# A change to a kernel

A Trainium2 kernel in Tile. Each change is traced through the code before it is run; then its result is given, and at the end why.

## The inputs

From the reference program:

~~~python
D_MODEL = 1024
BATCH = 1
SEQ = 1024
DEPTH = 1
N_MIXERS = 2
N_A_LAYERS = (DEPTH + N_MIXERS - 1) // N_MIXERS
N_B_LAYERS = DEPTH // N_MIXERS
A_HEADS = D_MODEL // 128
A_HEAD_DIM = 128
A_V_DIM = 128
Q_RANK = 256
KV_RANK = 256
IDX_HEADS = 8
IDX_DIM = 64
TOPK_MAX = 256
Q_BLOCK = 128
A_IN = Q_RANK + KV_RANK + IDX_DIM + IDX_HEADS
NUM_BUCKETS = 32
MAX_DISTANCE = 128
G_HEADS = 4
G_KD = D_MODEL // 2
G_VD = D_MODEL
G_DK = G_KD // G_HEADS
G_DV = G_VD // G_HEADS
G_RANK = 16
GATE_TAU = 16.0
CHUNK = 64
B_IN = 2 * G_KD + 2 * G_VD + G_RANK
D_FF = 2816
CONV_WIDTH = 3
EPS = 1e-6
kernel_name = "hybrid_dsa_gla_convffn"
_drawn_inputs = setup_inputs
def setup_inputs(seed: int = 0) -> dict:
    key = jax.random.key(seed)
    ks = iter(jax.random.split(key, 40))
    f32 = jnp.float32
    def w(shape, fan_in):
        return jax.random.normal(next(ks), shape, f32) * fan_in ** -0.5
    def gain(shape):
        return 1.0 + 0.05 * jax.random.normal(next(ks), shape, f32)
    def small(shape, s=0.02):
        return s * jax.random.normal(next(ks), shape, f32)
    nA, nB = N_A_LAYERS, N_B_LAYERS
    return {
        "x": jax.random.normal(next(ks), (BATCH, SEQ, D_MODEL), f32),
        "c": jax.random.normal(next(ks), (BATCH, D_MODEL), f32),
        "rel_bias": small((NUM_BUCKETS, A_HEADS), 0.2),
        "a_w_in": w((nA, D_MODEL, A_IN), D_MODEL),
        "a_g_cq": gain((nA, Q_RANK)),
        "a_g_ckv": gain((nA, KV_RANK)),
        "a_w_uq": w((nA, Q_RANK, A_HEADS * A_HEAD_DIM), Q_RANK),
        "a_w_uk": w((nA, A_HEADS, A_HEAD_DIM, KV_RANK), A_HEAD_DIM),
        "a_w_uv": w((nA, A_HEADS, KV_RANK, A_V_DIM), KV_RANK),
        "a_w_qi": w((nA, Q_RANK, IDX_HEADS * IDX_DIM), Q_RANK),
        "a_w_o": w((nA, A_HEADS * A_V_DIM, D_MODEL), A_HEADS * A_V_DIM),
        "b_w_in": w((nB, D_MODEL, B_IN), D_MODEL),
        "b_w_g2": w((nB, G_RANK, G_KD), G_RANK),
        "b_b_g": small((nB, G_KD)),
        "b_g_norm": gain((nB, G_VD)),
        "b_w_o": w((nB, G_VD, D_MODEL), G_VD),
        "ada_w": w((DEPTH, D_MODEL, 6 * D_MODEL), D_MODEL),
        "ada_b": small((DEPTH, 6 * D_MODEL)),
        "g_mix": gain((DEPTH, D_MODEL)),
        "g_ffn": gain((DEPTH, D_MODEL)),
        "f_w_in": w((DEPTH, D_MODEL, 2 * D_FF), D_MODEL),
        "f_conv_w": w((DEPTH, CONV_WIDTH, D_FF), CONV_WIDTH),
        "f_conv_b": small((DEPTH, D_FF)),
        "f_w_out": w((DEPTH, D_FF, D_MODEL), D_FF),
        "g_final": gain((D_MODEL,)),
    }
def setup_inputs(seed=0):
    import zlib
    import numpy as np
    out = dict(_drawn_inputs(seed))
    spreads = {}
    factors = {'rel_bias': 4.442, 'a_g_cq': 4.461, 'a_g_ckv': 3.092, 'g_mix': 3.35, 'f_conv_b': 6.658}
    for name, (base, spread) in spreads.items():
        noise = np.random.default_rng([zlib.crc32(name.encode()), seed]).standard_normal(out[name].shape)
        drawn = base * np.exp(spread * noise) if base else spread * noise
        out[name] = __import__('jax').numpy.asarray(drawn.astype(out[name].dtype))
    for name, factor in factors.items():
        out[name] = (out[name] * factor).astype(out[name].dtype)
    return out
~~~

## The kernel

This version passes the check below. Parts that the changes do not touch are left out, as marked.

~~~python
import heapq
import math
from contextlib import ExitStack
import numpy as np
import concourse.bass as bass
import concourse.tile as tile
from concourse import mybir
F = mybir.dt.float32
R = mybir.dt.float32r
U = mybir.dt.uint32
BF = mybir.dt.bfloat16
AF = mybir.ActivationFunctionType
OP = mybir.AluOpType
T, D, P = 1024, 1024, 128
NT, KD = T // P, D // P
H, HD, RANK = 8, 128, 256
IH, ID = 8, 64
A_IN = 584
NSEL = 256
DFF = 2816
NF = DFF // P
EPS = 1e-6
MASKED = -1.0e30
# ... lines 24 to 35 stand in the diff
D_LAG = 3
APART = 5
END_DVE = {(1, 0), (1, 1), (3, 0), (3, 1), (5, 0), (5, 1), (7, 1)}
END_LATER = (0.6, 1.9, 0.9, 1.4)
LOAD_AT = (3, 3)
FO_AT = (2, 4, 7)
def body(ctx, tc, a):
    nc = tc.nc
    pe, act, dve, pool = nc.tensor, nc.scalar, nc.vector, nc.gpsimd
    const = ctx.enter_context(tc.tile_pool(name="const", bufs=1))
    big_pool = ctx.enter_context(tc.tile_pool(name="big", bufs=2))
    slots = ctx.enter_context(tc.tile_pool(name="slots", bufs=NSLOT))
# ... lines 48 to 60 stand in the diff
        return const.tile([P, n], dt, name=name, tag=name, bufs=bufs)
    def split(dst_h, dst_l, src, low):
        act.copy(dst_h, src)
        low.tensor_tensor(dst_l, src, dst_h.bitcast(F), op=OP.subtract)
    def three(out, lh, ll, rh, rl, first, last):
        pe.matmul(out, lh, rh, start=first, stop=False)
        pe.matmul(out, lh, rl, start=False, stop=False)
        pe.matmul(out, ll, rh, start=False, stop=last)
    def pipelined(units, order):
        depth = max(lag for _, lag in order)
        for r in range(len(units) + depth):
            for s, lag in order:
                if 0 <= r - lag < len(units):
                    units[r - lag][s]()
    small = const.tile([P, 8 + 48 + 16 + 4 + 22 * 4 + 6 + 8], F, name="small")
    nc.sync.dma_start(small, a["small"])
    c_t = small[:, 0:8]
    adab = small[:, 8:56]
    gmix = small[:, 56:64]
    gffn = small[:, 64:72]
    gcq = small[:, 72:74]
    gckv = small[:, 74:76]
    convw = small[:, 76:142]
    convb = small[:, 142:164]
    zval = small[:, 164:170]
    iota8 = small[:, 170:178]
    ident = const.tile([P, P], F, name="ident")
    nc.sync.dma_start(ident, a["ident"])
    misc, misc_end = slot([P, 1024], F, "misc"), [0]
    def mis(n, dt=F):
        o = misc_end[0]
        misc_end[0] = o + n
        v = misc[:, o:o + n]
        return v if dt == F else v.bitcast(dt)
    tri = mis(P)
    ones = const.tile([P, P], F, name="ones")
    pool.memset(ones, 1.0)
    mhalf = col(1, "mhalf")
    pool.memset(mhalf, -0.5)
    cond = col(8, "cond")
    act.activation(cond, c_t, AF.Silu)
    def ada_load(m, k):
        w = slot([P, 1024], F, f"ada{m}_{k}")
        nc.sync.dma_start(w, a["ada_w"][k * P:(k + 1) * P, m * D:(m + 1) * D])
        return w
    def ada_step(acc, w, k):
        if k == 0:
            dve.tensor_scalar(acc, w, cond[:, 0:1], None, op0=OP.mult)
# ... lines 109 to 115 stand in the diff
        dve.tensor_tensor(out, ps[:, 0:8], adab[:, m * 8:(m + 1) * 8], op=OP.add)
        return out
    def ada_row(acc, m, name):
        row = slot([P, 1024], F, name)
        nc.sync.dma_start(row, bass.AP(tensor=a["ada_b"].tensor, offset=a["ada_b"].offset + m * D,
                                       ap=[[0, P], [1, D]]))
        ps = bank2("adar")
        for j in range(2):
            pe.matmul(ps[:, j * 512:(j + 1) * 512], ones, acc[:, j * 512:(j + 1) * 512], start=True, stop=True)
        dve.tensor_tensor(row, ps, row, op=OP.add)
        return row
    def ada_all(m):
        acc = slot([P, 1024], F, f"acc{m}")
        for k in range(KD):
            ada_step(acc, ada_load(m, k), k)
        return acc
    ada = {}
    def ada_piece(m, k):
        if k == 0:
            ada[m] = slot([P, 1024], F, f"acc{m}")
        ada_step(ada[m], ada_load(m, k), k)
    def rstd(ss, n, width, name):
        t = cyc(width, name, 4)
        dve.tensor_scalar(t, ss, 1.0 / n, EPS, op0=OP.mult, op1=OP.add)
        r = cyc(width, name + "r", 4)
        pool.tensor_tensor(r, t, mhalf.to_broadcast([P, width]), op=OP.pow)
        return r
    def bc(cols):
        return cols[:, :, None].to_broadcast([P, cols.shape[-1], P])
    def norm(src):
        ss = cyc(1, "ss", 4)
        xn = slot([P, 1024], F, "xn")
        act.activation(xn, src, AF.Square, accum_out=ss)
# ... lines 149 to 162 stand in the diff
        nc.sync.dma_start(x_in[t], a["x"][t * P:(t + 1) * P, :])
    def to_ht(t):
        ps = bank2("xt")
        for k in range(KD):
            pe.transpose(ps[:, k * P:(k + 1) * P], xns[t][:, k * P:(k + 1) * P], ident)
        hts[t] = slot([P, KD, P], R, "h_h"), slot([P, KD, P], R, "h_l")
        split(*hts[t], ps.rearrange("p (k t) -> p k t", k=KD), dve)
    load_x(0)
    load_x(1)
    acc_sc = slot([P, 1024], F, "acc1")
    ada_w = [ada_load(1, k) for k in range(KD)]
    win = [slot([P, A_IN], F, f"win{k}") for k in range(KD)]
    for k in range(KD):
        nc.sync.dma_start(win[k], a["a_w_in"][k * P:(k + 1) * P, :])
    nc.sync.dma_start(tri, a["tri"])
    load_x(2)
    load_x(3)
    xns[0] = norm(x_in[0])
    xns[1] = norm(x_in[1])
    to_ht(0)
    to_ht(1)
    for k in range(KD):
        ada_step(acc_sc, ada_w[k], k)
    sc_m = ada_cols(acc_sc, 1, "sc_m")
    a_m = col(8, "a_m")
    dve.scalar_tensor_tensor(a_m, sc_m, 1.0, gmix, op0=OP.add, op1=OP.mult)
    win_h = big([P, KD, A_IN], R, "win_h")
    win_l = big([P, KD, A_IN], R, "win_l")
    for k in range(KD):
        act.activation(win_h[:, k], win[k], AF.Copy, scale=a_m[:, k:k + 1])
        dve.scalar_tensor_tensor(win_l[:, k], win[k], a_m[:, k:k + 1], win_h[:, k].bitcast(F),
                                 op0=OP.mult, op1=OP.subtract)
    acc_sh = slot([P, 1024], F, "acc0")
    sh_row = slot([P, A_IN], F, "shrow")
    def shift_row():
        sh_m = ada_cols(acc_sh, 0, "sh_m")
        part = slot([P, A_IN], F, "part")
        for k in range(KD):
# ... lines 201 to 206 left out
        ps = bank2("shr")
# ... lines 208 to 211 left out
    cq_h, cq_l, ck_h, ck_l = {}, {}, {}, {}
    ki_h = slot([P, 1024], R, "kih")
    ki_l = slot([P, 1024], R, "kil")
    w_abs = mis(NT * IH).rearrange("p (t h) -> p t h", t=NT)
    w_sgn = mis(NT * IH).rearrange("p (t h) -> p t h", t=NT)
    c_w = (IH ** -0.5) * (ID ** -0.5)
    ps_a, cn_a = {}, {}
    def a_mm(t):
        h_h, h_l = hts[t]
        ps_a[t] = ps = bank2("win")
        for o0, c0, n in ((0, 0, 256), (512, 256, 328)):
            for k in range(KD):
                three(ps[:, o0:o0 + n], h_h[:, k], h_l[:, k], win_h[:, k, c0:c0 + n], win_l[:, k, c0:c0 + n],
                      k == 0, k == KD - 1)
    raws = {}
    def a_raw(t):
        ps = ps_a[t]
# ... lines 229 to 235 left out
    def a_norm(t):
# ... lines 237 to 243 left out
        rs = rstd(ss, RANK, 2, "rc")
# ... lines 245 to 253 left out
    def a_ct(t):
        cn = cn_a[t]
        hf, o = divmod(t, 4)
# ... lines 257 to 259 left out
        pt = bank2("ct")
# ... lines 261 to 266 left out
        sl = slice(o * P, (o + 1) * P)
# ... lines 268 to 272 left out
    def load_w2(src, c0, name):
        w = slot([P, 2, 512], F, name)
        nc.sync.dma_start(w, src.rearrange("(k p) n -> p k n", p=P)[:, :, c0:c0 + 512])
        wh = slot([P, 2, 512], R, name + "h")
        wl = slot([P, 2, 512], R, name + "l")
        split(wh, wl, w, pool)
        return wh, wl
    w_now = {}
    def prep(key):
        name, g = key
        w_now[key] = load_w2(a[name], g * 512, f"{name}{g}")
    wq = []
    def early():
        wq.extend(load_w2(a["a_w_qi"], 0, "wqi"))
        prep(("w_uv", 0))
        prep(("w_uv", 1))
    ada_w0 = [ada_load(0, k) for k in range(KD)]
    for t in range(4, NT):
        load_x(t)
    def a_in(t):
        if t < NT:
            xns[t] = norm(x_in[t])
    a_in(2)
    a_in(3)
    a_mm(0)
    to_ht(2)
    a_mm(1)
    a_raw(0)
    to_ht(3)
    for k in range(KD // 2):
        ada_step(acc_sh, ada_w0[k], k)
    a_in(4)
    a_mm(2)
    a_raw(1)
    to_ht(4)
    for k in range(KD // 2, KD):
        ada_step(acc_sh, ada_w0[k], k)
    a_in(5)
    a_mm(3)
    a_raw(2)
    part = shift_row()
    to_ht(5)
    a_in(6)
    a_mm(4)
    a_raw(3)
    shift_row2(part)
    to_ht(6)
    a_in(7)
    a_norm(0)
    a_mm(5)
    a_norm(1)
    to_ht(7)
# ... lines 325 to 327 left out
    a_mm(6)
# ... lines 329 to 334 left out
    a_mm(7)
    a_ct(3)
    a_norm(5)
    a_raw(6)
    kt = big([P, H, T], F, "kt")
    vv = big([P, NT, H * HD], F, "vv")
# ... lines 341 to 389 stand in the diff
                three(o, wq_h[:, k, j * P:(j + 1) * P], wq_l[:, k, j * P:(j + 1) * P],
                      cq_h[hf][:, k, t0:], cq_l[hf][:, k, t0:], k == 0, k == 1)
            v = slice(hf * 512 + t0, hf * 512 + 512)
            act.copy(ta[0:64, v], o[0:64])
# ... lines 394 to 399 stand in the diff
    a_raw(7)
    a_ct(5)
    run_fill()
    a_norm(7)
    run_fill()
    a_ct(6)
# ... lines 406 to 441 stand in the diff
        cand = mis(m, U)
        stepb = mis(m, U)
        cnt = mis(m)
        room = mis(m)
        eq = slot([P, 1024], F, "eq")
        cum = slot([P, 1024], F, "cum")
        def count(op, lim):
            for i, t in enumerate(tiles):
                n = (t + 1) * P
                s = lim if isinstance(lim, float) else lim[:, i:i + 1]
                dve.tensor_scalar(eq[:, :n], score[t][:, :n], s, 0.0, op0=op, op1=OP.add,
                                  accum_out=cnt[:, i:i + 1])
        count(OP.is_ge, 0.0)
        dve.tensor_scalar(b.bitcast(I32), cnt, float(NSEL), -1.0, op0=OP.is_ge, op1=OP.add)
        for bit in range(30, -1, -1):
            dve.tensor_scalar(cand, b, 1 << bit, None, op0=OP.bitwise_xor)
            count(OP.is_ge, cand.bitcast(F))
# ... lines 459 to 461 left out
        count(OP.is_gt, lim)
        dve.tensor_scalar(room, cnt, -1.0, float(NSEL), op0=OP.mult, op1=OP.add)
        for i, t in enumerate(tiles):
            n = (t + 1) * P
            sc = score[t][:, :n]
            dve.tensor_scalar(eq[:, :n], sc, lim[:, i:i + 1], None, op0=OP.is_equal)
            dve.tensor_tensor_scan(cum[:, :n], eq[:, :n], eq[:, :n], 0.0, op0=OP.add, op1=OP.bypass)
            dve.scalar_tensor_tensor(eq[:, :n], cum[:, :n], room[:, i:i + 1], eq[:, :n],
# ... lines 470 to 477 stand in the diff
        for i, t in enumerate(tiles):
            bn = mis(6)
            dve.bn_stats(bn, score[t][:, :256])
            dve.bn_aggr(mv[:, i], bn)
        sd = mis(m)
        pool.tensor_scalar(sd, mv[:, :, 1], 1e-30, None, op0=OP.add)
        pool.tensor_tensor(sd, sd, half.to_broadcast([P, m]), op=OP.pow)
        pt = mis(2 * m).rearrange("p (two m) -> p two m", two=2)
        lo = mis(2 * m).rearrange("p (two m) -> p two m", two=2)
        hi = mis(2 * m).rearrange("p (two m) -> p two m", two=2)
        thr, cnt = pt[:, 0], pt[:, 1]
        t1 = mis(m)
        nthr = mis(m)
        t2 = mis(m)
        mge = mis(m, U)
        mlt = mis(m, U)
# ... lines 494 to 501 left out
        def count(out, share=False):
            if share:
                dve.tensor_scalar(nthr, thr, -1.0, None, op0=OP.mult)
                for i, t in enumerate(tiles):
                    if t in ON_ACT:
                        n = (t + 1) * P
                        jk = slot([P, 1024], F, "jk")
                        act.activation(jk[:, :n], score[t][:, :n], AF.Sign, bias=nthr[:, i:i + 1],
                                       accum_out=out[:, i:i + 1])
            for i, t in enumerate(tiles):
                n = (t + 1) * P
                if not (share and t in ON_ACT):
                    dve.tensor_scalar(junks[i % 2][:, :n], score[t][:, :n], thr[:, i:i + 1], 0.0, op0=OP.is_ge, op1=OP.add,
                                      accum_out=out[:, i:i + 1])
                    yield
            if share:
                for i, t in enumerate(tiles):
                    if t in ON_ACT:
                        n = (t + 1) * P
                        dve.tensor_scalar(out[:, i:i + 1], out[:, i:i + 1], 0.5, n / 2.0, op0=OP.mult, op1=OP.add)
# ... lines 522 to 551 left out
        best = mis(8 * m).rearrange("p (m e) -> p m e", e=8)
        for i, t in enumerate(tiles):
            n = (t + 1) * P
            pen = slot([P, 1024], F, "pen")
            act.activation(pen[:, :n], score[t][:, :n], AF.Relu, scale=steep[:, i:i + 1], bias=t2[:, i:i + 1])
            dve.scalar_tensor_tensor(pen[:, :n], score[t][:, :n], sg[:, i:i + 1], pen[:, :n],
# ... lines 558 to 560 left out
        j8s = [mis(8), mis(8)]
        for i in range(m):
            j8 = j8s[i % 2]
            dve.scalar_tensor_tensor(j8, iota8, rank[:, i:i + 1], best[:, i], op0=OP.is_equal, op1=OP.mult,
                                     accum_out=thr[:, i:i + 1])
        dve.tensor_tensor(thr, thr, sg, op=OP.mult)
        yield from count(cnt)
        bad = mis(m)
# ... lines 569 to 577 stand in the diff
            exact(tiles, thr)
        for i, t in enumerate(tiles):
            n = (t + 1) * P
            dve.tensor_scalar(score[t][:, :n], score[t][:, :n], thr[:, i:i + 1], MASKED, op0=OP.is_lt, op1=OP.mult)
    half = col(1, "half")
# ... lines 583 to 606 stand in the diff
        if t < 2:
            if t == 1:
                pool.tensor_copy(mn[:, :, :P], nb[:, :, :P])
            j0 = 0 if t == 0 else P
            pool.tensor_tensor(mn[:, :, j0:j0 + P], nb[:, :, P:], tri[:, None, :].to_broadcast([P, 4, P]), op=OP.add)
# ... lines 612 to 671 stand in the diff
        far = n - nn
        st = {}
        def qk():
            pl = bank2("l")
            for c0 in range(0, n, 512):
                w = min(512, n - c0)
                pe.matmul(pl[:, c0:c0 + w], qt[h][:, t * P:(t + 1) * P], kt[:, h, c0:c0 + w], start=True, stop=True)
            mn = mns[t, h // 4][:, h % 4]
            lg = slot([P, 1024], F, "lg")
            st["lg"] = lg
            mx = cyc(2, "mx", 4)
            dve.tensor_tensor_reduce(out=lg[:, far:n], in0=pl[:, far:n], in1=mn[:, :nn], scale=-1.0, scalar=3.0e38,
                                     op0=OP.add, op1=OP.min, accum_out=mx[:, 0:1])
            m = mx[:, 0:1]
            if far:
                dve.tensor_tensor_reduce(out=lg[:, :far], in0=pl[:, :far], in1=score[t][:, :far], scale=-1.0,
                                         scalar=mx[:, 0:1], op0=OP.add, op1=OP.min, accum_out=mx[:, 1:2])
                m = mx[:, 1:2]
            if h == 0:
                rsum_t[t] = cyc(H, "rsum", 4)
            act.activation(lg[:, :n], lg[:, :n], AF.Exp, bias=m, scale=-1.0, accum_out=rsum_t[t][:, h:h + 1])
        def tr():
            lg = st["lg"]
            pt = bank2("pt")
            for k in range(t + 1):
                pe.transpose(pt[:, k * P:(k + 1) * P], lg[:, k * P:(k + 1) * P], ident)
# ... lines 698 to 717 stand in the diff
    def prep_wo(gt_m):
        k = len(wo)
        w = slot([P, 1024], F, f"wo{k}")
        nc.sync.dma_start(w, a["w_o"][k * P:(k + 1) * P, :])
        pool.tensor_tensor(w, w, gt_m, op=OP.mult)
        wh = slot([P, 1024], R, f"woh{k}")
        wl = slot([P, 1024], R, f"wol{k}")
        split(wh, wl, w, pool)
        wo.append((wh, wl))
    side = {}
    def at(r, f):
        side.setdefault(r, []).append(f)
    r = ADA_AT
    for m, nm in ((2, "gt_m"), (3, "sh_f"), (4, "sc_f"), (5, "gt_f")):
        for k in range(KD):
            at(int(r), lambda m=m, k=k: ada_piece(m, k))
            r += ADA_STEP
        done = ada_row if m in (2, 5) else ada_cols
        at(int(r) + 3, lambda m=m, nm=nm, done=done: ada.__setitem__(nm, done(ada[m], m, nm)))
    for r in WO_AT:
        at(r, lambda: prep_wo(ada["gt_m"]))
    for t in range(NT):
# ... lines 740 to 749 stand in the diff
    dve.scalar_tensor_tensor(a_f, ada["sc_f"], 1.0, gffn, op0=OP.add, op1=OP.mult)
    ada["a_f"] = a_f
    sh_f = ada["sh_f"]
    x1 = {}
# ... lines 754 to 759 left out
    def w0(t):
        if t == 0:
            load_xr(0)
        if t + 1 < NT:
            load_xr(t + 1)
        pt = bank2("ot")
        for k in range(KD):
            pe.transpose(pt[:, k * P:(k + 1) * P], o_sb[t][:, k], ident)
# ... lines 768 to 773 left out
        ps = bank2("wo")
# ... lines 775 to 787 left out
    def w2a(t, halves):
        hf, o = divmod(t, 4)
        hm[t] = g = slot([P, KD, P], F, f"hm{t}")
        for k in range(KD):
            pe.transpose(halves[k // 4][:, k % 4], xn1[t][:, k * P:(k + 1) * P], ident)
        for i in range(2):
            ks = slice(4 * i, 4 * i + 4)
            dve.tensor_tensor(g[:, ks], halves[i], bc(ada["a_f"][:, ks]), op=OP.mult)
        dve.tensor_tensor(g, g, bc(sh_f), op=OP.add)
    def w2b(t):
        hf, o = divmod(t, 4)
        g = hm[t]
        plain, other = ("b11", "s4") if hf == 0 else ("b22", "s3")
        sl = slice(o * P, (o + 1) * P)
# ... lines 802 to 808 left out
        pool.tensor_tensor(plo, base, ph.bitcast(F), op=OP.subtract)
        pool.tensor_tensor(olo, diff, oh.bitcast(F), op=OP.subtract)
# ... lines 811 to 826 left out
    def prep_sum(c, i):
        b0, b1, op, _ = prods[i]
# ... lines 829 to 845 left out
    def prep_down(c):
        w = fo[c][0]
        wh = slot([P, 1024], R, f"foh{c}")
        wl = slot([P, 1024], R, f"fol{c}")
        split(wh, wl, w, pool)
        fo[c] = wh, wl
    ut, vt, st, gs, bank_of = {}, {}, {}, {}, {}
    def bank(name):
        return banks.tile([P, 512], F, name=name, tag="bk")
    def product(c, i):
        bank_of[c, i] = ps = bank(f"m{i}")
        w = pair[c, i]
        rh, rl = comb[prods[i][3]][:2]
# ... lines 859 to 861 left out
    def after(c, i):
# ... lines 863 to 889 left out
        elif i == 6:
            v = vt[c]
            dve.tensor_tensor(v[:, hi_t], m, v[:, hi_t], op=OP.add)
            def gate():
# ... lines 894 to 897 left out
                def low():
# ... lines 899 to 904 left out
        ps = bank("dn")
# ... lines 906 to 920 left out
    def square(t, j):
        if j == 0:
            fin[t] = slot([P, 1024], F, "y"), slot([P, 1024], F, "sq"), cyc(2, "ss2", 4), cyc(2, "rc", 4), cyc(2, "rcr", 4)
        y, sq, ss, m, _ = fin[t]
# ... lines 925 to 928 left out
    def finish(t):
        y, _, ss, m, rs = fin[t]
        pool.tensor_scalar(m[:, 0:1], ss[:, 0:1], ss[:, 1:2], EPS, op0=OP.add, op1=OP.add)
        pool.tensor_tensor(rs[:, 0:1], m[:, 0:1], mhalf, op=OP.pow)
        def scale():
            whole = t < NT - 1
            for js in [slice(0, D)] if whole else [slice(0, 512), slice(512, D)]:
                if (t, js.stop // 512 - 1) in END_DVE:
                    dve.scalar_tensor_tensor(y[:, js], x1[t][:, js], rs[:, 0:1], gfin[:, js], op0=OP.mult, op1=OP.mult)
                else:
                    act.activation(y[:, js], y[:, js], AF.Copy, scale=rs[:, 0:1])
                (nc.sync if whole or js.start else nc.scalar).dma_start(a["out"][t * P:(t + 1) * P, js], y[:, js])
        later(END_LATER[2 + t % 2], scale)
    comb_big(("b11", "s4"))
    comb_big(("b22", "s3"))
    for r in range(NT):
        w0(r)
        if r == NT - 2:
            load_up(0, 1)
        if r == NT - 1:
            ring = slot([P, 2, 4, P], F, "ring")
            prep_split(0, 0)
            prep_sum(0, 1)
            prep_split(0, 1)
# ... lines 953 to 960 stand in the diff
    banks = ctx.enter_context(tc.tile_pool(name="banks", bufs=8, space=bass.MemoryType.PSUM))
    def two_banks():
        return [bank("xt").rearrange("p (k t) -> p k t", k=4) for _ in range(2)]
    sums = {}
    terms = {"s1": (0, 4), "s7": (4, 4), "s6": (0, 0)}
    def sum_tile(nm, o):
        if o == 0:
            sums[nm] = [slot([P, 2, 512], F, f"{nm}s{i}") for i in range(2)]
        sl = slice(o * P, (o + 1) * P)
        x, y = terms[nm]
        for i in range(2):
            dve.tensor_tensor(sums[nm][i][:, :, sl], hm[o][:, x + 2 * i:x + 2 * i + 2],
                              hm[4 + o][:, y + 2 * i:y + 2 * i + 2], op=OP.add)
    def sum_split(nm):
        h, lo = [], []
        for i in range(2):
            h.append(slot([P, 2, 512], R, f"{nm}h{i}"))
# ... lines 978 to 1029 left out
    plan.sort(key=lambda e: e[:2])
    def run_plan(now):
        while plan and plan[0][0] <= now:
            _, _, f, arg = plan.pop(0)
            f(*arg)
    def steps(p):
# ... lines 1036 to 1048 left out
    for p, (c, i) in enumerate(seq):
# ... lines 1050 to 1052 left out
        want = (7 * (c - 1) + i - D_LAG + 1) * 16 // 7
        if c == NF - 1:
            want = min(want, (NF - 2) * 2 * NT)
# ... lines 1056 to 1060 left out
    nc.sync.dma_start(gfin, bass.AP(tensor=a["g_final"].tensor, offset=a["g_final"].offset, ap=[[0, P], [1, D]]))
# ... lines 1062 to 1067 left out
    for t in range(NT):
# ... lines 1069 to 1073 left out
    while events:
        clock[0] = max(clock[0], events[0][0])
        heapq.heappop(events)[2]()
def _constants():
    dist = 255 - np.arange(384)
    n = np.maximum(dist, 0)
    ratio = np.log(np.maximum(n, 1).astype(np.float32) / np.float32(16)) / np.float32(math.log(8.0))
    large = np.minimum(16 + (ratio * 16).astype(np.int32), 31)
    bucket = np.where(n < 16, n, large)
    hot = (np.arange(32)[:, None] == bucket[None, :]).astype(np.float32)
    hot[31] -= 1.0
    tri = np.where(np.arange(P)[None, :] > np.arange(P)[:, None], MASKED, 0.0).astype(np.float32)
    return {"ident": np.eye(P, dtype=np.float32), "tri": tri, "onehot": hot, "dens": _quantiles()[1],
            "order": (-1.2e-38 * (1 + np.arange(T))).astype(np.float32)}
def _quantiles():
    n = (np.arange(2, NT)[None, :] * P + np.arange(P)[:, None] + 1).astype(np.float64)
    lo, hi = np.full(n.shape, -6.0), np.full(n.shape, 6.0)
    erf = np.vectorize(math.erf)
    for _ in range(50):
        mid = (lo + hi) / 2
        above = 0.5 * (1 - erf(mid / math.sqrt(2.0))) * n > NSEL
        lo, hi = np.where(above, mid, lo), np.where(above, hi, mid)
    d = n * np.exp(-lo * lo / 2) / math.sqrt(2 * math.pi)
    return lo.astype(np.float32), d.astype(np.float32)
def _arrays(i):
    c = np.ascontiguousarray
    def cols(v, n):
        return v.reshape(n, P).T
    small = np.concatenate([
        cols(i["c"][0], 8), cols(i["ada_b"][0], 48), cols(i["g_mix"][0], 8), cols(i["g_ffn"][0], 8),
        cols(i["a_g_cq"][0], 2), cols(i["a_g_ckv"][0], 2),
        cols(i["f_conv_w"][0].reshape(-1), 3 * NF), cols(i["f_conv_b"][0], NF), _quantiles()[0],
        np.tile(np.arange(8, dtype=np.float32), (P, 1))], axis=1)
    arrays = {
        "x": i["x"][0], "small": small, "ada_w": i["ada_w"][0], "ada_b": i["ada_b"][0],
        "rel_bias": i["rel_bias"], "a_w_in": i["a_w_in"][0], "a_w_qi": i["a_w_qi"][0],
        "w_uq": i["a_w_uq"][0],
        "w_ukt": i["a_w_uk"][0].transpose(2, 0, 1).reshape(RANK, H * HD),
        "w_uv": i["a_w_uv"][0].transpose(1, 0, 2).reshape(RANK, H * HD),
        "w_o": i["a_w_o"][0],
        "f_w_in": i["f_w_in"][0].reshape(KD, P, 2, NF, P).transpose(3, 1, 2, 0, 4).reshape(NF, P, 2, KD * P),
# ... lines 1115 to 1118 left out
def kernel(**inputs):
    import concourse.bacc as bacc
    from concourse.bass_utils import run_bass_kernel_spmd
    arrays = _arrays({k: np.asarray(v) for k, v in inputs.items()})
    nc = bacc.Bacc("TRN2", target_bir_lowering=False, num_devices=1)
    aps = {k: nc.dram_tensor(f"in_{k}", v.shape, mybir.dt.from_np(v.dtype), kind="ExternalInput").ap()
           for k, v in arrays.items()}
    aps["out"] = nc.dram_tensor("out_0", (T, D), F, kind="ExternalOutput").ap()
# ... lines 1127 to 1130 left out
~~~

## The check

Each version is built for the chip and then run in the instruction-level simulator with its race detector on. The run must end, and the outputs must be finite and agree with the reference within bounds. A version can fail by a data race, a semaphore race, a deadlock, NaN or inf, wrong values, a read of memory that it has not written, or a refusal by the build. The simulator fills memory that was never written with NaN and refuses most reads of bytes that still belong to an earlier tile. Tile gives a tile its slot at its first write; tiles of one tag take their slots in the order in which the code first writes them, while other ready work may be reordered; a deadlock over slots is found when the kernel is built.

## Change 1, to the kernel above

~~~diff
--- before.py
+++ after.py
@@ -24,12 +24,17 @@
 NEAR = 2 * P
 NSLOT = 35
 PASSES = 5
-FILL_B = (20, 40)
+FILL_A = 4
+FILL_1 = (3, 8, 13, 18, 23, 28)
+FILL_2 = (0, 2, 4, 6, 8, 10)
+SPLIT = 6
+LAGS = ((0, 0), (1, 1), (2, 2), (3, 3))
+STEPS_D = (0, 2, 4, 6, 8, 10, 12, 14, 16, 18)
 STEEP = 2.0 ** 26
-TOPK_STEPS = 44
-ADA_AT, ADA_STEP = 2, 1.1
+TOPK_STEPS = 26
+ADA_AT, ADA_STEP = 10, 0.9
 ON_ACT = (5, 7)
-WO_AT = (18, 30, 38, 41, 44, 46, 48, 49)
+WO_AT = (24, 32, 38, 41, 44, 46, 48, 49)
 I32 = mybir.dt.int32
 LATER = (1.5, 3.0, 1.5)
 LEAD = 2
@@ -48,13 +53,15 @@
     dram = ctx.enter_context(tc.tile_pool(name="dram", bufs=1, space=bass.MemoryType.DRAM))
     ctx.enter_context(tc.manual_schedule())
     psum_ctx = ctx.enter_context(ExitStack())
-    psum = psum_ctx.enter_context(tc.tile_pool(name="psum", bufs=4, space=bass.MemoryType.PSUM))
+    psum = psum_ctx.enter_context(tc.tile_pool(name="psum", bufs=3, space=bass.MemoryType.PSUM))
     def big(shape, dt, name):
         return big_pool.tile(shape, dt, name=name, tag="big")
     def slot(shape, dt, name):
         return slots.tile(shape, dt, name=name, tag="slot")
     def bank2(name):
         return psum.tile([P, 1024], F, name=name, tag="ps")
+    def bank1(name):
+        return psum.tile([P, 512], F, name=name, tag="one", bufs=2)
     def col(n, name, dt=F):
         return const.tile([P, n], dt, name=name)
     def cyc(n, name, bufs, dt=F):
@@ -109,7 +116,7 @@
         else:
             dve.scalar_tensor_tensor(acc, w, cond[:, k:k + 1], acc, op0=OP.mult, op1=OP.add)
     def ada_cols(acc, m, name):
-        ps = bank2("adac")
+        ps = bank1("adac")
         for k in range(KD):
             pe.matmul(ps[:, k:k + 1], acc[:, k * P:(k + 1) * P], ones[:, 0:1], start=True, stop=True)
         out = col(8, name)
@@ -149,14 +156,6 @@
         rs = rstd(ss, D, 1, "rx")
         dve.tensor_scalar(xn, src, rs, None, op0=OP.mult)
         return xn
-    def modulate_t(xn, amul, shift, out_h, out_l, low):
-        ps = bank2("xt")
-        for k in range(KD):
-            pe.transpose(ps[:, k * P:(k + 1) * P], xn[:, k * P:(k + 1) * P], ident)
-        t = slot([P, KD, P], F, "ht")
-        dve.tensor_tensor(t, ps.rearrange("p (k t) -> p k t", k=KD), bc(amul), op=OP.mult)
-        dve.tensor_tensor(t, t, bc(shift), op=OP.add)
-        split(out_h, out_l, t, low)
     x_in, xns, hts = {}, {}, {}
     def load_x(t):
         x_in[t] = slot([P, 1024], F, f"x{t}")
@@ -341,49 +340,49 @@
     wq_h, wq_l = wq
     def unit_kq(name, g, h, dst, ch, cl, scale):
         wh, wl = w_now[name, g]
-        ps = bank2("kp")
         for hf in range(2):
+            ps = bank1("kp")
             for k in range(2):
-                three(ps[:, hf * 512:(hf + 1) * 512], wh[:, k, h * P:(h + 1) * P], wl[:, k, h * P:(h + 1) * P],
+                three(ps, wh[:, k, h * P:(h + 1) * P], wl[:, k, h * P:(h + 1) * P],
                       ch[hf][:, k], cl[hf][:, k], k == 0, k == 1)
-        if scale:
-            act.activation(dst, ps, AF.Copy, scale=scale)
-        else:
-            act.copy(dst, ps)
+            half_t = dst[:, hf * 512:(hf + 1) * 512]
+            if scale:
+                act.activation(half_t, ps, AF.Copy, scale=scale)
+            else:
+                act.copy(half_t, ps)
     def unit_v(g, t):
         wh, wl = w_now["w_uv", g]
-        ps = bank2("vp")
-        for j in range(2):
-            hf, o = divmod(t + j, 4)
+        for u in (t, t + 1):
+            ps = bank1("vp")
+            hf, o = divmod(u, 4)
             for k in range(2):
                 sl = slice(o * P, (o + 1) * P)
-                three(ps[:, j * 512:(j + 1) * 512], ck_h[hf][:, k, sl], ck_l[hf][:, k, sl],
-                      wh[:, k], wl[:, k], k == 0, k == 1)
-        act.copy(vv[:, t:t + 2, g * 512:(g + 1) * 512], ps.rearrange("p (j n) -> p j n", j=2))
+                three(ps, ck_h[hf][:, k, sl], ck_l[hf][:, k, sl], wh[:, k], wl[:, k], k == 0, k == 1)
+            act.copy(vv[:, u, g * 512:(g + 1) * 512], ps)
+    qt = {}
     fill = []
     for t0 in (0, 4):
         for g in range(2):
             for t in (t0, t0 + 2):
                 fill.append((("w_uv", g), lambda g=g, t=t: unit_v(g, t)))
-    qt = {}
-    def unit_q(g, h):
-        unit_kq("w_uq", g, h, qt[4 * g + h], cq_h, cq_l, HD ** -0.5)
     for g in range(2):
         for h in range(4):
             fill.append((("w_ukt", g), lambda g=g, h=h: unit_kq("w_ukt", g, h, kt[:, 4 * g + h], ck_h, ck_l, None)))
-            fill.append((("w_uq", g), lambda g=g, h=h: unit_q(g, h)))
-    keys = [("w_uv", 0), ("w_uv", 1), ("w_ukt", 0), ("w_uq", 0), ("w_ukt", 1), ("w_uq", 1)]
+    for g in range(2):
+        for h in range(4):
+            fill.append((("w_uq", g), lambda g=g, h=h: unit_kq("w_uq", g, h, qt[4 * g + h], cq_h, cq_l, HD ** -0.5)))
+    keys = [("w_uv", 0), ("w_uv", 1), ("w_ukt", 0), ("w_ukt", 1), ("w_uq", 0), ("w_uq", 1)]
     def run_fill():
         key, f = fill.pop(0)
         f()
         i = keys.index(key)
-        if all(k != key for k, _ in fill) and i + 2 < len(keys):
-            prep(keys[i + 2])
+        if all(k != key for k, _ in fill) and i + 3 < len(keys):
+            prep(keys[i + 3])
     qi = [slot([P, 1024], R, f"qi{h}") for h in range(IH)]
     def q_idx(hf):
         t0 = 256 if hf == 0 else 0
         for j in range(4):
-            ps = bank2("qi")
+            ps = bank1("qi")
             ta, tb = qi[2 * j], qi[2 * j + 1]
             o = ps[:, t0:512]
             for k in range(2):
@@ -394,6 +393,16 @@
             act.copy(tb[64:128, v], o[64:128])
             dve.tensor_tensor(ta[64:128, v], o[0:64], ta[0:64, v].bitcast(F), op=OP.subtract)
             dve.tensor_tensor(tb[0:64, v], o[64:128], tb[64:128, v].bitcast(F), op=OP.subtract)
+    relb = slot([32, H], F, "relb")
+    nc.sync.dma_start(relb, a["rel_bias"])
+    oneh = slot([32, 384], F, "oneh")
+    nc.sync.dma_start(oneh, a["onehot"])
+    ps = bank1("rb")
+    pe.matmul(ps[0:H, 0:384], relb, oneh, start=True, stop=True)
+    line = slot([H, 384], F, "line")
+    act.copy(line, ps[0:H, 0:384])
+    skew = dram.tile([H, P, 384], F, name="skew")
+    nc.sync.dma_start(skew, line[:, None, :].to_broadcast([H, P, 384]))
     a_ct(4)
     q_idx(0)
     a_norm(6)
@@ -406,36 +415,31 @@
     run_fill()
     a_ct(7)
     run_fill()
+    prep(("w_ukt", 0))
     q_idx(1)
     order = slot([P, 1024], F, "order")
     nc.sync.dma_start(order, bass.AP(tensor=a["order"].tensor, offset=a["order"].offset, ap=[[0, P], [1, T]]))
     score = {}
-    for t in range(2, NT):
-        score[t] = slot([P, 1024], F, f"score{t}")
-    nu = 0
-    for t in range(2, NT):
+    def b_unit(t, h):
         n = (t + 1) * P
         n2 = max(n - 512, 256) if n > 512 else 0
         sc = score[t]
-        for h in range(IH):
-            ps = bank2("ix")
-            q = qi[h][:, t * P:(t + 1) * P]
-            for c0, w in ((0, min(n, 512)), (512, n2)):
-                if w:
-                    pe.matmul(ps[:, c0:c0 + w], q, ki_h[:, c0:c0 + w], start=True, stop=False)
-                    pe.matmul(ps[:, c0:c0 + w], q, ki_l[:, c0:c0 + w], start=False, stop=True)
-            rl = slot([P, 1024], F, "rl")
-            act.activation(rl[:, :n], ps[:, :n], AF.Relu, scale=w_abs[:, t, h:h + 1])
-            if h == 0:
-                dve.scalar_tensor_tensor(sc[:, :n], rl[:, :n], w_sgn[:, t, h:h + 1], order[:, :n],
-                                         op0=OP.mult, op1=OP.add)
-            else:
-                dve.scalar_tensor_tensor(sc[:, :n], rl[:, :n], w_sgn[:, t, h:h + 1], sc[:, :n],
-                                         op0=OP.mult, op1=OP.add)
-            nu += 1
-            if nu in FILL_B:
-                run_fill()
-        dve.tensor_tensor(sc[:, t * P:n], sc[:, t * P:n], tri, op=OP.add)
+        ps = bank2("ix")
+        q = qi[h][:, t * P:(t + 1) * P]
+        for c0, w in ((0, min(n, 512)), (512, n2)):
+            if w:
+                pe.matmul(ps[:, c0:c0 + w], q, ki_h[:, c0:c0 + w], start=True, stop=False)
+                pe.matmul(ps[:, c0:c0 + w], q, ki_l[:, c0:c0 + w], start=False, stop=True)
+        rl = slot([P, 1024], F, "rl")
+        act.activation(rl[:, :n], ps[:, :n], AF.Relu, scale=w_abs[:, t, h:h + 1])
+        dve.scalar_tensor_tensor(sc[:, :n], rl[:, :n], w_sgn[:, t, h:h + 1], (sc if h else order)[:, :n],
+                                 op0=OP.mult, op1=OP.add)
+        if h == IH - 1:
+            dve.tensor_tensor(sc[:, t * P:n], sc[:, t * P:n], tri, op=OP.add)
+    def b_pair(t):
+        score[t] = slot([P, 1024], F, f"score{t}")
+        score[t + 1] = slot([P, 1024], F, f"score{t + 1}")
+        return [lambda h=h, u=u: b_unit(u, h) for h in range(IH) for u in (t, t + 1)]
     def exact(tiles, thr):
         m = len(tiles)
         b = mis(m, U)
@@ -470,8 +474,11 @@
                                      op0=OP.is_le, op1=OP.mult)
             dve.scalar_tensor_tensor(sc, sc, lim[:, i:i + 1], eq[:, :n], op0=OP.is_gt, op1=OP.add)
         dve.memset(thr, 0.5)
+    small_end = []
     def topk(tiles, passes):
         m = len(tiles)
+        small_end.append(misc_end[0])
+        misc_end[0] = small_end[0]
         z = zval[:, tiles[0] - 2:tiles[0] - 2 + m]
         mean = mis(m * 2)
         mv = mean.rearrange("p (m two) -> p m two", two=2)
@@ -569,9 +576,9 @@
         dve.tensor_scalar(bad, cnt, float(NSEL), None, op0=OP.not_equal)
         bads = mis(1)
         dve.tensor_reduce(out=bads, in_=bad, axis=mybir.AxisListType.X, op=OP.add)
-        tot = const.tile([1, 1], F, name="tk_tot")
+        tot = const.tile([1, 1], F, name="tk_tot", tag="tk_tot")
         pool.tensor_reduce(out=tot, in_=bads, axis=mybir.AxisListType.C, op=OP.add)
-        toti = const.tile([1, 1], I32, name="tk_toti")
+        toti = const.tile([1, 1], I32, name="tk_toti", tag="tk_toti")
         dve.tensor_copy(toti, tot)
         some = dve.value_load(toti[0:1, 0:1], min_val=0, max_val=P * m)
         with tc.If(some != 0):
@@ -583,24 +590,15 @@
     pool.memset(half, 0.5)
     dens = mis(6)
     nc.sync.dma_start(dens, a["dens"])
-    relb = slot([32, H], F, "relb")
-    nc.sync.dma_start(relb, a["rel_bias"])
-    oneh = slot([32, 384], F, "oneh")
-    nc.sync.dma_start(oneh, a["onehot"])
-    ps = bank2("rb")
-    pe.matmul(ps[0:H, 0:384], relb, oneh, start=True, stop=True)
-    line = slot([H, 384], F, "line")
-    act.copy(line, ps[0:H, 0:384])
-    skew = dram.tile([H, P, 384], F, name="skew")
-    nc.sync.dma_start(skew, line[:, None, :].to_broadcast([H, P, 384]))
-    near = [slot([P, 4, NEAR], F, f"near{i}") for i in range(2)]
-    for i in range(2):
-        nc.sync.dma_start(near[i], bass.AP(tensor=skew.tensor, offset=skew.offset + 4 * i * P * 384 + 127,
-                                           ap=[[383, P], [P * 384, 4], [1, NEAR]]))
     o_sb = {}
     po_t = {}
     rsum_t = {}
-    mns = {}
+    mns, near = {}, []
+    def load_near():
+        for i in range(2):
+            near.append(slot([P, 4, NEAR], F, f"near{i}"))
+            nc.sync.dma_start(near[i], bass.AP(tensor=skew.tensor, offset=skew.offset + 4 * i * P * 384 + 127,
+                                               ap=[[383, P], [P * 384, 4], [1, NEAR]]))
     def make_mn(t, i):
         mns[t, i] = mn = slot([P, 4, NEAR], F, "mn")
         nb = near[i]
@@ -612,60 +610,79 @@
         else:
             n = (t + 1) * P
             pool.tensor_tensor(mn, nb, score[t][:, None, n - NEAR:n].to_broadcast([P, 4, NEAR]), op=OP.add)
-    def small_d(t, h):
-        n = (t + 1) * P
+    def small_d(h):
         st = {}
+        at = ((0, 0, P), (1, P, 2 * P))
         def qk():
             st["ps"] = ps = bank2("sm")
-            pe.matmul(ps[:, 0:n], qt[h][:, t * P:n], kt[:, h, 0:n], start=True, stop=True)
+            for t, c0, n in at:
+                pe.matmul(ps[:, c0:c0 + n], qt[h][:, t * P:t * P + P], kt[:, h, 0:n], start=True, stop=True)
             st["lg"] = lg = slot([P, 1024], F, "lg")
             mx = cyc(2, "mx", 4)
-            dve.tensor_tensor_reduce(out=lg[:, :n], in0=ps[:, :n], in1=mns[t, h // 4][:, h % 4, :n], scale=-1.0,
-                                     scalar=3.0e38, op0=OP.add, op1=OP.min, accum_out=mx[:, 0:1])
-            rs = cyc(2, "rsm", 4)
-            act.activation(lg[:, :n], lg[:, :n], AF.Exp, bias=mx[:, 0:1], scale=-1.0, accum_out=rs[:, 0:1])
-            st["rs"] = rs
+            st["rs"] = rs = cyc(4, "rsm", 4)
+            for t, c0, n in at:
+                dve.tensor_tensor_reduce(out=lg[:, c0:c0 + n], in0=ps[:, c0:c0 + n],
+                                         in1=mns[t, h // 4][:, h % 4, :n], scale=-1.0,
+                                         scalar=3.0e38, op0=OP.add, op1=OP.min, accum_out=mx[:, t:t + 1])
+            for t, c0, n in at:
+                act.activation(lg[:, c0:c0 + n], lg[:, c0:c0 + n], AF.Exp, bias=mx[:, t:t + 1], scale=-1.0,
+                               accum_out=rs[:, t:t + 1])
             if h == 0:
-                o_sb[t] = slot([P, H, HD], F, f"o{t}")
+                for t in range(2):
+                    o_sb[t] = slot([P, H, HD], F, f"o{t}")
         def tr():
-            for k in range(t + 1):
+            for k in range(3):
                 pe.transpose(st["ps"][:, 512 + k * P:512 + (k + 1) * P], st["lg"][:, k * P:(k + 1) * P], ident)
-            act.copy(st["lg"][:, 512:512 + n], st["ps"][:, 512:512 + n])
-            dve.reciprocal(st["rs"][:, 1:2], st["rs"][:, 0:1])
+            act.copy(st["lg"][:, 512:896], st["ps"][:, 512:896])
+            dve.reciprocal(st["rs"][:, 2:4], st["rs"][:, 0:2])
         def pv():
-            po = st["ps"][:, 0:HD]
-            for k in range(t + 1):
-                pe.matmul(po, st["lg"][:, 512 + k * P:512 + (k + 1) * P], vv[:, k, h * HD:(h + 1) * HD],
-                          start=k == 0, stop=k == t)
-            act.activation(o_sb[t][:, h], po, AF.Copy, scale=st["rs"][:, 1:2])
+            for t, c0, n in at:
+                po = st["ps"][:, t * P:t * P + HD]
+                for k in range(t + 1):
+                    pe.matmul(po, st["lg"][:, 512 + c0 + k * P:512 + c0 + (k + 1) * P],
+                              vv[:, k, h * HD:(h + 1) * HD], start=k == 0, stop=k == t)
+                act.activation(o_sb[t][:, h], po, AF.Copy, scale=st["rs"][:, 2 + t:3 + t])
         return qk, tr, pv
-    for h in range(H):
-        qt[h] = slot([P, T], F, f"q{h}")
-    while len(fill) > 2 * H:
-        run_fill()
-    for t in range(2):
-        for i in range(2):
-            make_mn(t, i)
-    work = []
-    smalls = [[small_d(t, h) for t in range(2)] for h in range(H)]
+    def interleave(work, gen, steps, first=0):
+        done = 0
+        for i, f in enumerate(work):
+            f()
+            while gen is not None and done < (i + 1 - first) * steps / (len(work) - first):
+                done += 1
+                if next(gen, 0) == 0:
+                    gen = None
+        return gen
+    def drain(gen):
+        if gen is not None:
+            for _ in gen:
+                pass
+    smalls = [small_d(h) for h in range(H)]
     def emit(h, stage):
-        return [smalls[h][t][stage] for t in range(2)] if 0 <= h < H else []
-    for h in range(H + 2):
-        work += emit(h - 2, 2)
+        return [smalls[h][stage]] if 0 <= h < H else []
+    def with_fills(work, at):
+        out = []
+        for i, f in enumerate(work):
+            out += [f] + [run_fill] * at.count(i)
+        return out
+    for f in with_fills(b_pair(2) + b_pair(4), FILL_1):
+        f()
+    search = topk(tuple(range(2, SPLIT)), PASSES)
+    work = with_fills(b_pair(6), FILL_2)
+    nfill = 16 - FILL_A - len(FILL_1) - len(FILL_2)
+    def make_small():
+        for h in range(H):
+            qt[h] = slot([P, T], F, f"q{h}")
+        load_near()
+        for t in range(2):
+            for i in range(2):
+                make_mn(t, i)
+    work += [run_fill] * nfill + [make_small]
+    for h in range(H + 3):
         work += [run_fill] * (h < H)
         work += emit(h - 1, 0)
-        work += [run_fill] * (h < H)
-        work += emit(h - 1, 1)
-    search = topk(tuple(range(2, NT)), PASSES)
-    steps = TOPK_STEPS
-    done = 0
-    for i, _ in enumerate(search):
-        want = min(len(work), (i + 1) * len(work) // steps)
-        while done < want:
-            work[done]()
-            done += 1
-    for f in work[done:]:
-        f()
+        work += emit(h - 2, 1)
+        work += emit(h - 3, 2)
+    drain(interleave(work, search, TOPK_STEPS))
     def stages_d(t, h):
         n = (t + 1) * P
         nn = min(n, NEAR)
@@ -698,20 +715,21 @@
             st["p"] = slot([P, 1024], F, "ptb")
             act.copy(st["p"][:, :n], pt[:, :n])
         def pv():
-            if h == 0:
-                po_t[t] = bank2("o")
-            po = po_t[t]
+            if h % 4 == 0:
+                po_t[t] = bank1("o")
+            po = po_t[t][:, h % 4 * HD:(h % 4 + 1) * HD]
             for k in range(t + 1):
-                pe.matmul(po[:, h * HD:(h + 1) * HD], st["p"][:, k * P:(k + 1) * P], vv[:, k, h * HD:(h + 1) * HD],
+                pe.matmul(po, st["p"][:, k * P:(k + 1) * P], vv[:, k, h * HD:(h + 1) * HD],
                           start=k == 0, stop=k == t)
         def fin():
-            if h == H - 1:
-                po = po_t[t]
-                rinv = cyc(H, "rinv", 2)
-                dve.reciprocal(rinv, rsum_t[t])
+            if h == 0:
                 o_sb[t] = slot([P, H, HD], F, f"o{t}")
-                dve.tensor_tensor(o_sb[t], po.rearrange("p (h v) -> p h v", h=H),
-                                  rinv[:, :, None].to_broadcast([P, H, HD]), op=OP.mult)
+            if h % 4 == 3:
+                h4 = slice(h - 3, h + 1)
+                rinv = cyc(4, "rinv", 4)
+                dve.reciprocal(rinv, rsum_t[t][:, h4])
+                dve.tensor_tensor(o_sb[t][:, h4], po_t[t].rearrange("p (h v) -> p h v", h=4),
+                                  rinv[:, :, None].to_broadcast([P, 4, HD]), op=OP.mult)
         return [qk, tr, pv, fin]
     units = [stages_d(t, h) for t in range(2, NT) for h in range(H)]
     wo = []
@@ -740,10 +758,17 @@
         for i in range(2):
             if t >= 2:
                 at(max(0, 8 * (t - 2) + 4 * i - 6), lambda t=t, i=i: make_mn(t, i))
-    for r in range(len(units) + 3):
+    search = topk(tuple(range(SPLIT, NT)), PASSES)
+    for r in range(len(units) + LAGS[-1][1]):
+        if search is not None and r in STEPS_D:
+            for _ in range(STEPS_D.count(r)):
+                next(search, 0)
+        if r == max(STEPS_D) + 1:
+            drain(search)
+            search = None
         for f in side.get(r, []):
             f()
-        for s, lag in ((0, 0), (1, 1), (2, 2), (3, 3)):
+        for s, lag in LAGS:
             if 0 <= r - lag < len(units):
                 units[r - lag][s]()
     a_f = col(8, "a_f")
@@ -953,8 +978,7 @@
         if r >= 1:
             w1(r - 1)
         if r >= 2:
-            pt = bank2("xt").rearrange("p (i k t) -> p i k t", i=2, k=4)
-            w2a(r - 2, [pt[:, 0], pt[:, 1]])
+            w2a(r - 2, [bank1("xt").rearrange("p (k t) -> p k t", k=4) for _ in range(2)])
             w2b(r - 2)
     w1(NT - 1)
     psum_ctx.close()
~~~

### Trace

1. The hunks in order.
- Constants: `FILL_A`, `FILL_1`, `FILL_2`, `SPLIT`, `LAGS`, `STEPS_D`; new step counts.
- `psum` falls to 3 buffers; `bank1` adds tag "one", `[P, 512]` F, 2 buffers. `ada_cols` moves to `bank1`; `modulate_t` is removed.
- `unit_kq`, `unit_v` and `q_idx` use `bank1`. The fill list is reordered and `run_fill` prepares `keys[i + 3]`.
- The bias table (`relb`, `oneh`, `line`, `skew`) moves earlier; `prep(("w_ukt", 0))` is added.
- The score loop becomes `b_unit`/`b_pair`.
- `topk` resets `misc_end[0]`; `tk_tot` and `tk_toti` get tags. `near` loads in `load_near`.
- `small_d` joins t=0 and t=1; `interleave` and `drain` are new.
- `stages_d` accumulates four heads per `bank1("o")`; `fin` runs at `h % 4 == 3`.
- The D loop steps a second search; `w2a` takes two `bank1` tiles.

2. PSUM space. "ps" takes 3 x 2 banks and "one" takes 2 x 1 bank, 8 in all. The Trainium skill's PSUM page gives 8 banks of 2 KiB per partition, and `[P, 512]` F is exactly 2 KiB. It fits.

3. Does every fill find its weights and `qt`? There are 8 `w_uv`, 8 `w_ukt` and 8 `w_uq` units, 24 in all. Four `run_fill()` calls are printed after `a_ct(5)`, `a_norm(7)`, `a_ct(6)` and `a_ct(7)`; they match `FILL_A = 4`. They do the t0=0 units of both halves.
`FILL_1` then does the four t0=4 units and `w_ukt` 0 heads 0 and 1. `FILL_2` does heads 2 and 3 and all of `w_ukt` 1. That is 16, so `nfill` is 0. `make_small` creates `qt[h]`, and eight `run_fill` follow, all `w_uq`.
Preps: `w_uv` 0 and 1 come from `early`, `w_ukt` 0 is explicit, finishing `w_uv` 0 prepares `w_ukt` 1, finishing `w_uv` 1 prepares `w_uq` 0, and finishing `w_ukt` 0 prepares `w_uq` 1. Every key is written into `w_now` before its first use.

4. Score units. `b_pair(2)` sets `score[2]` and `score[3]` before its lambdas run. At h=0 the operand is `order`, later `sc`; `tri` is added at h=7. The first trip writes `sc[:, :384]` before anything reads it. The search over 2 to 5 starts as a generator and is only advanced in `interleave`, after both pairs ran. `b_unit` for 6 and 7 writes other tiles. Nothing fails here.

5. Does the generator's step test end early? `next(gen, 0) == 0` compares the yielded `None` with 0, which is false, so only exhaustion ends it. `drain` runs the remainder.

6. `misc` reuse. On the second call `misc_end[0] = small_end[0]` hands out the first search's columns again. The first search was drained, and these are accesses to one tile, whose order Tile tracks. Some lines of `topk` are left out; the printed ones write `mean` and `cnt` style columns anew.

7. `small_d`. Logits take columns 0:128 (t=0) and 128:384 (t=1), each a single `start=True, stop=True` matmul, so clearing the bank's written bits loses no open sum. `mns[0, i]` is written in 0:128 and `mns[1, i]` in 0:256, equal to the `n` read. `tr` transposes three blocks into 512:896 and `act.copy` reads the same 384 columns. `pv` for t=1 reads `lg[:, 640:896]`, blocks 1 and 2. `rs` is written 0:2, then 2:4, then read 2 or 3.

8. Are 3 "ps" slots enough for these? At loop trip h, `qk(h-1)` opens a tile while h-2 and h-3 are still open; h-4 ended with its `pv` in the trip before. That is 3 live tiles. `run_fill` takes from "one", not "ps". No wait cycle appears.

9. `mns` and `near`. `near` is filled by `load_near()` inside `make_small`, before any `make_mn`. The `skew` write is now earlier than its reads, on the same DRAM tile as before.

10. `stages_d`: which tile does `fin` read? The lines are `if h % 4 == 0: po_t[t] = bank1("o")` in `pv`, and `po_t[t].rearrange("p (h v) -> p h v", h=4)` in `fin` when `h % 4 == 3`. The dictionary key is `t` alone, while two tiles per `t` now exist.
The D loop runs `for s, lag in LAGS` with `(2, 2)` before `(3, 3)`. In round r it calls `pv` of unit r-2, then `fin` of unit r-3.

11. By hand for t=2 (units 0 to 7).
- r=2: `pv` of h=0 sets `po_t[2]` to tile X and writes X columns 0:128.
- r=3, 4, 5: `pv` of h=1, 2, 3 write X columns 128:512. `fin` of h=0, 1, 2 does not reduce.
- r=6: `pv` of unit 4 (h=4) runs first, rebinds `po_t[2]` to a new tile Y and writes Y columns 0:128. Then `fin` of unit 3 (h=3) runs, looks up `po_t[2]` and gets Y.
The lookup happens at the call, so nothing kept X. The `dve.tensor_tensor` reads Y columns 0:512, of which 128:512 have not been written as Y; `pv` of h=5, 6, 7 is issued in rounds 7, 8 and 9.

12. Does something order a write of Y ahead of that read? No: h=5's matmul comes later in the code, so Tile makes it wait for the read, not the reverse. Y's slot is one of two "one" banks used earlier by `unit_kq` and others, so columns 128:512 still hold an older tile's data. Even in a fresh bank they would be NaN.

13. The other group. At h=7, `fin` runs in the round in which `pv` of t=3, h=0 sets `po_t[3]`, a different key, so that lookup is right. The old code opened one tile per `t` at `h == 0` and finished at `h == H - 1`, and therefore never met the overwrite. The fault repeats at h=3 of each t from 2 to 7.

14. Would a deadlock on tag "one" come first? X's last access is `pv` of h=3, so X frees without `fin`. `adac` tiles are written and read within one call. Two slots suffice, and no cycle stands in front of the read.

15. Remaining places. The second search is drained at r=19; `make_mn(6, 0)` stands at r=26 and uses finished scores. `rinv` of width 4 with 4 buffers matches `rsum_t[t][:, h4]`. `w2a` uses two "one" tiles at once, which the two slots allow.

16. Weighing. Space, fills, slots and the small stage hold on the printed lines. The read in step 11 follows from program order alone, so it occurs on every schedule: `fin` of t=2, h=3 should be refused as a read of three 128-column blocks that its tile has never written. Wrong or NaN values would be only its consequence. The forecast is a failure by such a read.

Verdict before the run: it reads memory that it has not written, or goes out of bounds (chance of passing: 3 in 100).

### Result

The version read memory that it had not written, or went out of bounds.

~~~text
RuntimeError: Attempt to read data for psum tensor o_2721 (id: 155) accessed memory that's potentially conflicting with
  - kp_2221 (line 64, 
~~~

## Trying a fix

Steps 10 and 11 found this: `o_2721` is the tile the early lookup reaches, and `kp_2221` is the older tenant of its bank, from `unit_kq`; line 64 is `bank1`. The message is cut there. Each half needs its own key, in `pv` and `fin`.

~~~diff
--- before.py
+++ after.py
@@ -717,6 +717,6 @@
         def pv():
             if h % 4 == 0:
-                po_t[t] = bank1("o")
-            po = po_t[t][:, h % 4 * HD:(h % 4 + 1) * HD]
+                po_t[t, h // 4] = bank1("o")
+            po = po_t[t, h // 4][:, h % 4 * HD:(h % 4 + 1) * HD]
             for k in range(t + 1):
                 pe.matmul(po, st["p"][:, k * P:(k + 1) * P], vv[:, k, h * HD:(h + 1) * HD],
@@ -729,5 +729,5 @@
                 rinv = cyc(4, "rinv", 4)
                 dve.reciprocal(rinv, rsum_t[t][:, h4])
-                dve.tensor_tensor(o_sb[t][:, h4], po_t[t].rearrange("p (h v) -> p h v", h=4),
+                dve.tensor_tensor(o_sb[t][:, h4], po_t[t, h // 4].rearrange("p (h v) -> p h v", h=4),
                                   rinv[:, :, None].to_broadcast([P, 4, HD]), op=OP.mult)
         return [qk, tr, pv, fin]
~~~

With `h // 4` in the key, `fin` at h=3 reads the tile that heads 0 to 3 filled, even after h=4 opened the next. The first tile now lives until that `fin`, so both "one" slots are briefly taken. An `adac` tile comes from `side` before `pv` in its round and is released by its own read, so no cycle appears. A fault later in the D loop or in the second search may still be hidden. Chance of passing: 87 in 100.

The patched version passed the check.

The run confirms that the patched version passes the whole check; it was not run on a chip. The patch cures the fault and gives up no part of the change. "Each half needs its own key" is too strong: `(3, 3)` before `(2, 2)` in `LAGS` would also put `fin` of h=3 ahead of the rebinding, though no run tested that. The loop bound `len(units) + LAGS[-1][1]` takes its lag from the last entry, so with that order it would also have to be kept at 3, or the last unit's `fin` would never be called. The same key serves every `t` from 2 to 7.

## Why change 1 failed

The rule comes from the description of the check: the simulator refuses most reads of bytes that still belong to an earlier tile. A name looked up when a stage is called gives the tile bound last, not the one that the lagging stage's unit filled.

The old kernel opened one `bank2("o")` at h=0 and read it at `h == H - 1`, so no rebinding fell between.

A chip would be harmed by the code alone: head 0 would get head 4's sums, and heads 1 to 3 leftovers (not run).

The trace in hindsight. The forecast of the trace was right. Steps 10 to 12 decided it, and they hold.

Step 6 rests partly on left-out lines of `topk`. The first result bears out steps 2 and 12 as far as the build and the run went, but it did not test what comes after that read. The patched version ran to the end and passed, so nothing that the read had hidden, the second search and the later "one" tiles included, failed the check.

To carry over. When an accumulator is split into several tiles per outer index in a staggered pipeline, check that the dictionary key tells the tiles apart, and run by hand the round where the next tile is bound before the lagging stage looks up the last one.
